# A change to a kernel

A Trainium2 kernel in Tile. Each change is traced through the code before it is run; then its result is given, and at the end why.

## The reference

~~~python
import numpy as np
def setup_inputs():
    batch, seq_len, num_heads, head_dim = (8, 2048, 16, 64)
    return {'x': np.random.randn(batch, seq_len, num_heads, head_dim).astype(np.float32), 'cos': np.random.randn(seq_len, head_dim // 2).astype(np.float32), 'sin': np.random.randn(seq_len, head_dim // 2).astype(np.float32)}
def reference(x: np.ndarray, cos: np.ndarray, sin: np.ndarray) -> np.ndarray:
    head_dim = x.shape[-1]
    x1 = x[..., :head_dim // 2].copy()
    x2 = x[..., head_dim // 2:].copy()
    cos = cos[None, :, None, :].copy()
    sin = sin[None, :, None, :].copy()
    out1 = x1 * cos - x2 * sin
    out2 = x1 * sin + x2 * cos
    return np.concatenate([out1, out2], axis=-1).astype(np.float32)
import numpy as _np_drawn
_drawn = setup_inputs
def setup_inputs():
    _np_drawn.random.seed(165775339)
    return _drawn()
~~~

## The kernel

This version passes the check below.

~~~python
from contextlib import ExitStack
import concourse.bass as bass
import concourse.tile as tile
from concourse import bass_utils, mybir
from concourse._compat import with_exitstack
@with_exitstack
def kernel_body(
    ctx: ExitStack,
    tc: tile.TileContext,
    x: bass.AP,
    cos: bass.AP,
    sin: bass.AP,
    out: bass.AP,
):
    nc = tc.nc
    f16 = mybir.dt.float16
    f32 = mybir.dt.float32
    B, S, H, D = x.shape
    Dh = D // 2
    P = nc.NUM_PARTITIONS
    J = S // P
    NBUF = 5
    const_pool = ctx.enter_context(tc.tile_pool(name="rope_const", bufs=1))
    io_pool = ctx.enter_context(tc.tile_pool(name="rope_io", bufs=1))
    tmp_pool = ctx.enter_context(tc.tile_pool(name="rope_tmp", bufs=1))
    JA = 2
    head = const_pool.tile([P, JA, H, D], f32)
    x0 = x[0].rearrange("(p j) h d -> p j (h d)", j=J)
    sin_f = const_pool.tile([P, J, Dh], f32)
    cos_f = const_pool.tile([P, J, Dh], f32)
    cos_h = const_pool.tile([P, J, Dh], f16)
    sin_h = const_pool.tile([P, J, D], f16)
    nc.sync.dma_start(out=sin_f, in_=sin.rearrange("(p j) d -> p j d", j=J))
    nc.sync.dma_start(
        out=head.rearrange("p j h d -> p (j h d)"),
        in_=x0[:, 0:JA, :].rearrange("p j f -> p (j f)"),
    )
    nc.sync.dma_start(out=cos_f, in_=cos.rearrange("(p j) d -> p j d", j=J))
    buf = io_pool.tile([P, NBUF, J, H, D], f16)
    ring = []
    def in_ring(dma):
        if ring:
            tc.add_manual_dep(
                dma.ins,
                ring[-1].ins.name,
                mybir.DependencyInfo(mybir.DependencyClass.NoSync, mybir.DependencyReason.DATA),
                reason="order of the ring",
            )
        ring.append(dma)
        return dma
    def load(b, n=1):
        k = b % NBUF
        if n == 1:
            j0 = JA if b == 0 else 0
            dst = buf[:, k, j0:J, :, :].rearrange("p j h d -> p (j h d)")
            src = x[b].rearrange("(p j) h d -> p j (h d)", j=J)[:, j0:J, :].rearrange("p j f -> p (j f)")
        else:
            dst = buf[:, k : k + n, :, :, :].rearrange("p b j h d -> p b (j h d)")
            src = x[b : b + n].rearrange("b (p j) h d -> p b (j h d)", j=J)
        in_ring(nc.gpsimd.dma_start(out=dst, in_=src))
    def store(b, n=1, j0=0, j1=J):
        k = b % NBUF
        if n == 1:
            src = buf[:, k, j0:j1, :, :].rearrange("p j h d -> p (j h d)")
            dst = out[b].rearrange("(p j) h d -> p j (h d)", j=J)[:, j0:j1, :].rearrange("p j f -> p (j f)")
        else:
            src = buf[:, k : k + n, :, :, :].rearrange("p b j h d -> p b (j h d)")
            dst = out[b : b + n].rearrange("b (p j) h d -> p b (j h d)", j=J)
        return in_ring(nc.gpsimd.dma_start(out=dst, in_=src))
    def rotate(b, j0=0, j1=J):
        v = tmp_pool.tile([P, J, H, D], f16)
        n = j1 - j0
        js = slice(j0, j1)
        xt = buf[:, b % NBUF, js, :, :]
        shape = [P, n, H, 2, Dh]
        sin_b = sin_h[:, js, :].rearrange("p j (e d) -> p j e d", e=2).unsqueeze(2).to_broadcast(shape)
        cos_b = cos_h[:, js, :].unsqueeze(2).to_broadcast([P, n, 2 * H, Dh])
        xe = xt.rearrange("p j h (e d) -> p j h e d", e=2)
        nc.vector.tensor_mul(
            out=v[:, js, :, :].rearrange("p j h (e d) -> p j h e d", e=2),
            in0=xe[:, :, :, ::-1, :],
            in1=sin_b,
        )
        xw = xt.rearrange("p j h (e d) -> p j (h e) d", d=Dh)
        nc.vector.tensor_mul(out=xw, in0=xw, in1=cos_b)
        xa = xt.rearrange("p j h d -> p (j h d)")
        nc.vector.tensor_add(out=xa, in0=xa, in1=v[:, js, :, :].rearrange("p j h d -> p (j h d)"))
    load(0)
    load(1)
    nc.scalar.copy(out=sin_h[:, :, Dh:D], in_=sin_f)
    nc.scalar.mul(out=sin_h[:, :, 0:Dh], in_=sin_f, mul=-1.0)
    nc.scalar.copy(
        out=buf[:, 0, 0:JA, :, :].rearrange("p j h d -> p (j h d)"),
        in_=head.rearrange("p j h d -> p (j h d)"),
    )
    nc.scalar.copy(out=cos_h, in_=cos_f)
    rotate(0, 0, JA)
    store(0, 1, 0, 1)
    load(2, 2)
    load(4)
    rotate(0, JA, J)
    store(0, 1, 1, J)
    rotate(1)
    early = store(1)
    rotate(2)
    store(2)
    load(5, 2)
    load(7)
    rotate(3)
    rotate(4)
    store(3, 2)
    rotate(5)
    rotate(6)
    store(5, 2)
    rotate(7)
    gate = store(7, 1, 0, 9)
    store(7, 1, 9, J - JA)
    probe = const_pool.tile([16, 128], f32)
    for n in range(1, 17):
        d = nc.sync.dma_start(out=probe[0:n, :], in_=sin.rearrange("(p j) d -> p (j d)", j=J)[0:n, 0:128])
        if n == 1:
            tc.add_manual_dep(
                d.ins,
                early.ins.name,
                mybir.DependencyInfo(mybir.DependencyClass.Sync, mybir.DependencyReason.DATA),
                reason="behind this part",
            )
    last = buf[:, 7 % NBUF, J - JA : J, :, :].rearrange("p j h d -> p (j h d)")
    dst = out[B - 1].rearrange("(p j) h d -> p j (h d)", j=J)[:, J - JA : J, :].rearrange("p j f -> p (j f)")
    nc.scalar.copy(out=head.rearrange("p j h d -> p (j h d)"), in_=last)
    end = nc.sync.dma_start(out=dst, in_=head.rearrange("p j h d -> p (j h d)"))
    tc.add_manual_dep(
        end.ins,
        gate.ins.name,
        mybir.DependencyInfo(mybir.DependencyClass.Sync, mybir.DependencyReason.DATA),
        reason="the last rows go out behind this part",
    )
_INS = ['x', 'cos', 'sin']
_OUTS = [((8, 2048, 16, 64), 'float32')]
def kernel(**inputs):
    import numpy as _np
    import concourse.bacc as _bacc
    import concourse.tile as _tile
    from concourse import mybir as _mybir
    from concourse.bass_utils import run_bass_kernel_spmd as _run
    nc = _bacc.Bacc("TRN2", target_bir_lowering=False, num_devices=1)
    arrays, args = {}, []
    for name in _INS:
        a = _np.ascontiguousarray(inputs[name])
        if a.dtype.kind in "iu":
            a = a.astype(_np.int64)
        arrays[f"in_{name}_dram"] = a
        args.append(nc.dram_tensor(f"in_{name}_dram", a.shape, _mybir.dt.from_np(a.dtype), kind="ExternalInput").ap())
    for i, (shape, dtype) in enumerate(_OUTS):
        dt = _mybir.dt.from_np(_np.dtype(dtype))
        args.append(nc.dram_tensor(f"out_{i}_dram", shape, dt, kind="ExternalOutput").ap())
    with _tile.TileContext(nc) as tc:
        kernel_body(tc, *args)
    r = _run(nc, [arrays], core_ids=[0])
    got = tuple(r.results[0][f"out_{i}_dram"] for i in range(len(_OUTS)))
    return got[0]
~~~

## The check

Each version is built for the chip and then run in the instruction-level simulator with its race detector on. The run must end, and the outputs must be finite and agree with the reference within bounds. A version can fail by a data race, a semaphore race, a deadlock, NaN or inf, wrong values, a read of memory that it has not written, or a refusal by the build. The simulator fills memory that was never written with NaN and refuses most reads of bytes that still belong to an earlier tile. Tile gives a tile its slot at its first write; tiles of one tag take their slots in the order in which the code first writes them, while other ready work may be reordered; a deadlock over slots is found when the kernel is built.

## Change 1, to the kernel above

~~~diff
--- before.py
+++ after.py
@@ -50,7 +50,7 @@
         return dma
     def load(b, n=1):
         k = b % NBUF
-        if n == 1:
+        if n == 2:
             j0 = JA if b == 0 else 0
             dst = buf[:, k, j0:J, :, :].rearrange("p j h d -> p (j h d)")
             src = x[b].rearrange("(p j) h d -> p j (h d)", j=J)[:, j0:J, :].rearrange("p j f -> p (j f)")
@@ -60,7 +60,7 @@
         in_ring(nc.gpsimd.dma_start(out=dst, in_=src))
     def store(b, n=1, j0=0, j1=J):
         k = b % NBUF
-        if n == 1:
+        if n == 2:
             src = buf[:, k, j0:j1, :, :].rearrange("p j h d -> p (j h d)")
             dst = out[b].rearrange("(p j) h d -> p j (h d)", j=J)[:, j0:j1, :].rearrange("p j f -> p (j f)")
         else:
@@ -116,9 +116,9 @@
     gate = store(7, 1, 0, 9)
     store(7, 1, 9, J - JA)
     probe = const_pool.tile([16, 128], f32)
-    for n in range(1, 17):
+    for n in range(2, 17):
         d = nc.sync.dma_start(out=probe[0:n, :], in_=sin.rearrange("(p j) d -> p (j d)", j=J)[0:n, 0:128])
-        if n == 1:
+        if n == 2:
             tc.add_manual_dep(
                 d.ins,
                 early.ins.name,
~~~

### Trace

1. The hunks, in order.
 - `load`: the test `n == 1` becomes `n == 2`. It touches `buf` slots `k` and the `x` slices.
 - `store`: the same test changes. It touches `buf` slots, the ranges `j0:j1` and the `out` slices.
 - Probe loop: `range(1, 17)` becomes `range(2, 17)`, and the manual dependence moves to `n == 2`. It touches `probe` and the queue of `nc.sync`.

2. Loads with n = 1. `load(0)` now takes the else branch: `dst = buf[:, k : k + n, ...]` is `buf[:, 0:1]`, 128 x 1 x 16384 elements, and `src = x[0:1]` has the same shape. It also covers rows 0 to 1, formerly left to the head copy. Could that race with `nc.scalar.copy(out=buf[:, 0, 0:JA, ...])`? Both write one tile, the load is written first in the code, and Tile tracks write-after-write on tiles, so the copy waits. Both carry x rows in f16. The cast from f32 stays on GpSimd, where the Trainium skill's DMA page puts casting DMAs. `load(1)`, `load(4)` and `load(7)` fill slots 1, 4 and 2 in full. This closes.

3. Loads with n = 2. `load(2, 2)` takes the first branch: `j0 = 0`, `dst = buf[:, 2, 0:16, ...]`, `src = x[2]`. Nothing in that branch uses `n`, so x[3] is not loaded. `load(5, 2)` has k = 0 and writes slot 0 from x[5] only; x[6] is not loaded into slot 1.

4. Who else writes slot 3 before `rotate(3)`? The writers of `buf` are the loads (slots 0, 1, 2, 4, then 0 and 2), the head copy (slot 0) and the in-place products and sums of `rotate` itself. Blocks 0, 1 and 2 use slots 0, 1 and 2. Nothing writes slot 3. `buf` has one allocation with `bufs=1`, so no earlier tile holds those bytes.

5. The first read is in `rotate(3)`: `xt = buf[:, 3, 0:16, :, :]`, read by `tensor_mul` with `in0=xe[:, :, :, ::-1, :]`. Those bytes hold the NaN fill. The product in `v` is NaN, `xw * cos_b` is NaN and the sum is NaN. No schedule supplies data, since no load of x[3] exists. Does the NaN reach an output? `store(3, 2)` takes the first branch with k = 3 and writes `out[3]` from slot 3. So it does.

6. Is anything refused or blocked earlier? `store(0, 1, 0, 1)` takes the else branch and ignores its range: it sends all of slot 0, with rows 2 to 15 still unrotated. Those rows were written by `load(0)`, so the read is defined. `rotate(0, JA, J)` overwrites rows which that store reads, so Tile makes the rotation wait for the store. `store(0, 1, 1, J)` then reads the rotated rows and rewrites all of `out[0]`. The two writes are ordered through the rotation, and the later one is correct.

7. The tail. `store(7, 1, 0, 9)` and `store(7, 1, 9, J - JA)` both write all of `out[7]` from slot 2. `in_ring` gives only `NoSync` between them, and the DMA page says that a shared queue does not order completions. `end` also writes rows 14 and 15, with a printed wait on `gate` only. Whether Tile orders overlapping writes to the DRAM output is not in the printed lines. If it does not, this is a race, but it comes after `rotate(7)`, later than step 5.

8. The rest of the output. `rotate(6)` acts on slot 1, which holds the rotated block 1: finite and wrong. `store(5, 2)` writes `out[5]` only, and `store(3, 2)` writes `out[3]` only, so `out[4]` and `out[6]` get no write at all. These are further faults in the result.

9. The probe loop. Trips run from 2 to 16, the first taking the dependence on `early`; partitions 0 to n-1 of a 16-partition tile stay in bounds. `early = store(1)` still returns the DMA. No consumer reads `probe`. This closes, with no cycle: `early` is issued independently of the probes.

10. Shapes and space. No tile grows. The singleton block dimension matches on both sides of each changed DMA with n = 1, and the first branch has no block dimension on either side. The build has no visible ground to refuse.

11. Ranking: the unwritten slot 3 is certain on every schedule and is met at `rotate(3)`, before the tail. A whole-tile view sees `buf` as written, so the fault should show through the NaN fill, first as a NaN in the vector product and then in `out[3]`. A report worded as a read of unwritten memory is the near alternative; a race on `out[7]` and wrong values come behind.

Verdict before the run: it produces NaN or inf (chance of passing: 1 in 100).

### Result

The version read memory that it had not written, or went out of bounds.

~~~text
RuntimeError: Attempt to read data for sbuf tensor buf_72 (id: 11) accessed memory that's uninitialized
~~~

## Why change 1 failed

Another version passed the same check. Against the failing version:

~~~diff
--- before.py
+++ after.py
@@ -50,7 +50,7 @@
         return dma
     def load(b, n=1):
         k = b % NBUF
-        if n == 2:
+        if n == 99:
             j0 = JA if b == 0 else 0
             dst = buf[:, k, j0:J, :, :].rearrange("p j h d -> p (j h d)")
             src = x[b].rearrange("(p j) h d -> p j (h d)", j=J)[:, j0:J, :].rearrange("p j f -> p (j f)")
@@ -60,7 +60,7 @@
         in_ring(nc.gpsimd.dma_start(out=dst, in_=src))
     def store(b, n=1, j0=0, j1=J):
         k = b % NBUF
-        if n == 2:
+        if n == 99:
             src = buf[:, k, j0:j1, :, :].rearrange("p j h d -> p (j h d)")
             dst = out[b].rearrange("(p j) h d -> p j (h d)", j=J)[:, j0:j1, :].rearrange("p j f -> p (j f)")
         else:
@@ -118,7 +118,7 @@
     probe = const_pool.tile([16, 128], f32)
     for n in range(2, 17):
         d = nc.sync.dma_start(out=probe[0:n, :], in_=sin.rearrange("(p j) d -> p (j d)", j=J)[0:n, 0:128])
-        if n == 2:
+        if n == 99:
             tc.add_manual_dep(
                 d.ins,
                 early.ins.name,
~~~

In the failing version `if n == 2:` in `load` sends `load(2, 2)` into the first branch. That branch never uses `n`: `dst = buf[:, k, j0:J, :, :]` with `k = 2` and `j0 = 0` fills slot 2 from `x[2]`. No other line loads `x[3]`; the remaining loads write slots 1, 4, 0 and 2, and the head copy writes slot 0. Slot 3 of `buf` is therefore unwritten when `rotate(3)` takes `xt = buf[:, b % NBUF, js, :, :]` with 3 % 5 = 3. The message names only the tensor `buf_72`, so the first `tensor_mul` of `rotate(3)`, reading `in0=xe[:, :, :, ::-1, :]`, is the likely reader.

The rule, from the message and the check, is that a vector product's read of unwritten memory stops the run.

In the passing kernel `if n == 1:` sent `load(2, 2)` to the else branch, whose `buf[:, k : k + n, ...]` covers slots 2 and 3. The repair's `if n == 99:` in `load` is never true, so every load takes that branch and slot 3 is filled. It is a cure. A chip would be harmed too, though not run: the code never brings in `x[3]`, so `out[3]` would come from stale bytes.

The trace in hindsight. The cause was right, but the way it shows was not. Steps 3 to 5 decided it: `load(2, 2)` fills slot 2 alone and `rotate(3)` reads slot 3.

Step 11 is false: the fault "should show through the NaN fill, first as a NaN in the vector product". The run stopped on the uninitialized read of `buf`. "A whole-tile view sees `buf` as written" was a guess about the checker; the check that stopped the run was finer than that. In step 5 the NaN product and its way into `out[3]` are false for the same reason: the run ended at the read, before any product was made.

Step 7 left open whether the overlapping writes to `out[7]` are ordered. The passing version has them too, and its run reported no race; this settles nothing about the chip. The lack of writes to `out[4]` and `out[6]` in step 8 is gone in the passing version, which stores both blocks of each pair.

To carry over. When a change swaps which calls take a branch, check whether the branch uses the count it is given, and list the slots that each call still writes before the first read. A slot that nothing writes can be stopped at the read itself, before any NaN appears.
